# A change to a kernel

A Trainium2 kernel in raw Bass. Each change is traced through the code before it is run; then its result is given, and at the end why.

## The inputs

From the reference program:

~~~python
D_MODEL = 2048
BATCH = 1
SEQ = 256
DEPTH = 1
HEAD_DIM = 128
DIL_GROUPS = ((128, 1), (512, 4), (2048, 16))
HEADS_PER_DIL_GROUP = 4
N_HEADS_A = HEADS_PER_DIL_GROUP * len(DIL_GROUPS)
N_HEADS_B = 4
WIDTH_A = N_HEADS_A * HEAD_DIM
WIDTH_B = N_HEADS_B * HEAD_DIM
A_OUT = HEADS_PER_DIL_GROUP * HEAD_DIM
D_IN = 3 * WIDTH_A + 3 * WIDTH_B + 2 * D_MODEL
D_FF = 5632
CONV_WIDTH = 3
PLE_DIM = 256
BLOCK = 128
RMS_EPS = 1e-6
ALIBI_MAX = 8.0
DEPTH_2 = 2
CTX_LEN = 256
GRID_W = 64
EPS = 1e-6
POOL_WINDOWS = (2, 4, 8, 16)
POOL_W = D_MODEL // 2
POOL_GROUP = POOL_W // len(POOL_WINDOWS)
CONV_W = D_MODEL // 2
CONV_K = 3
EVEN_IN = 2 * POOL_W + 4 * CONV_W
HG_DK = 128
HG_HEADS = D_MODEL // HG_DK
HG_DV = D_MODEL // HG_HEADS
HG_K = HG_HEADS * HG_DK
HG_V = HG_HEADS * HG_DV
ODD_IN = 3 * HG_K + 2 * HG_V
CHUNK = 64
N_EVEN = (DEPTH_2 + 1) // 2
N_ODD = DEPTH_2 // 2
_drawn_inputs = setup_inputs
def setup_inputs(seed=0):
    out = dict(first_inputs(seed))
    for name, value in second_inputs(seed + 1).items():
        if name != "x":
            out[name + "_2"] = value
    return out
def setup_inputs(seed=0):
    import zlib
    import numpy as np
    out = dict(_drawn_inputs(seed))
    spreads = {}
    factors = {'conv_b': 6.645,
     'ctx_2': 4.322,
     'c_ctx_2': 5.385,
     'ada_b_2': 5.484,
     'post_g_2': 4.877,
     'ev_pool_scale_2': 5.483,
     'ev_conv_b_2': 33.071,
     'od_onorm_g_2': 7.424,
     'lb_logits_2': 4.428}
    for name, (base, spread) in spreads.items():
        noise = np.random.default_rng([zlib.crc32(name.encode()), seed]).standard_normal(out[name].shape)
        drawn = base * np.exp(spread * noise) if base else spread * noise
        out[name] = __import__('jax').numpy.asarray(drawn.astype(out[name].dtype))
    for name, factor in factors.items():
        out[name] = (out[name] * factor).astype(out[name].dtype)
    return out
~~~

## The kernel

This version passes the check below. Parts that the changes do not touch are left out, as marked.

~~~python
import numpy as np
import concourse.bass as bass
from concourse import mybir
F32 = mybir.dt.float32
F32R = mybir.dt.float32r
BF16 = mybir.dt.bfloat16
I32 = mybir.dt.int32
ALU = mybir.AluOpType
ACT = mybir.ActivationFunctionType
AX = mybir.AxisListType
D = 2048
T = 256
# ... lines 13 to 40 left out
class Plan:
# ... lines 42 to 90 left out
    def modulate(self, W):
        steps = [(l, pair, n) for l in range(2) for pair in range(6) for n in range(16)]
        muls = []
        for i, (l, pair, n) in enumerate(steps):
# ... lines 95 to 99 left out
            steps[i] = x
            muls += [(x, v) for v in range(x.vectors)]
        self.steps = steps
# ... lines 103 to 122 left out
        for x in steps:
            old = RING
            if x.i >= ADA_SLOTS:
                ch = self.chunks[steps[x.i - ADA_SLOTS].c]
# ... lines 127 to 439 left out
def sync(m, e):
# ... lines 441 to 444 left out
    for ch in plan.chunks:
# ... lines 446 to 453 left out
        for x in ch.loads:
            if x.i >= ADA_SLOTS:
                e.wait_ge(S("ada_mul"), plan.steps[x.i - ADA_SLOTS].count)
# ... lines 457 to 472 left out
def gpsimd(m, e):
# ... lines 474 to 510 left out
    e.wait_ge(S("ada_mul"), plan.steps[-1].count)
# ... lines 512 to 538 left out
class Tensor(Engine):
# ... lines 540 to 662 left out
        for i in range(4):
            for b in range(2):
                t = e.transpose(m.PS[4 + i // 2][:, 256 * (i % 2) + 128 * b:256 * (i % 2) + 128 * b + 128],
                                m.mt1[:, b, 128 * i:128 * i + 128], m.ident)
        t.then_inc(S("mix_t"), 1)
    def gains(self, l):
        m, S, e = self.m, self.S, self.e
        e.wait_ge(S("mods"), l + 1)
        e.transpose(m.PS[(4, 6)[l]][:, 0:128], m.G[:, :], m.ident).then_inc(S("gt"), 1)
    def attention_a(self):
        m, S, e = self.m, self.S, self.e
        G = self.plan.by["in11"]
        for n in range(8):
            h, q = divmod(n, 2)
            nk = 128 * (q + 1)
            blocks = [(g, kb) for g in range(3) for kb in range(q + 1)]
            if 0 < n < 6:
                yield
            elif n == 0:
                yield
                yield
            e.wait_ge(S(f"set{G.s}"), G.freed)
            if n:
                e.wait_ge(S("aa_y"), n)
            for g in range(3):
                t = e.matmul(m.PS[4 + g // 2][:, (g % 2) * 256:(g % 2) * 256 + nk],
                             m.qa[:, 4 * g + h, q * 128:q * 128 + 128], m.ka[:, 4 * g + h, 0:nk],
                             start=True, stop=True, skip_group_check=True)
            t.then_inc(S("aa_s"), 1)
            yield
            yield
            yield
            yield
            e.wait_ge(S("aa_p"), n + 1)
            for i, (g, kb) in enumerate(blocks):
                t = e.transpose(m.PS[4 + i // 4][:, (i % 4) * 128:(i % 4) * 128 + 128],
                                m.Sx[:, g, kb * 128:kb * 128 + 128], m.ident)
            t.then_inc(S("aa_tr"), 1)
            yield
            if n < 6:
                yield
            e.wait_ge(S("aa_pt"), n + 1)
            for i, (g, kb) in enumerate(blocks):
                c0 = (4 * g + h) * 128
                t = e.matmul(m.PS[5][:, 384:512], m.va[:, kb, c0:c0 + 128], m.PT[:, i * 128:i * 128 + 128],
                             start=i == 0, stop=i == len(blocks) - 1, skip_group_check=True)
            t.then_inc(S("aa_o"), 1)
            yield
    def attention_b(self):
        m, S, e = self.m, self.S, self.e
        tri = m.cst[:, CB["tri"]:CB["tri"] + 128]
        B = m.PS[7]
        G = self.plan.by["in11"]
        for h in range(4):
            for _ in range(2 + (h > 0)):
                yield
            e.wait_ge(S(f"set{G.s}"), G.freed)
            if h:
                e.wait_ge(S("ab_y"), h)
            e.matmul(B[:, 0:256], m.kb[:, h, 0:128], m.qb[:, h, :], start=True, stop=True, skip_group_check=True)
            e.matmul(B[:, 256:384], m.kb[:, h, 128:256], m.qb[:, h, 128:256], start=True, stop=True,
                     skip_group_check=True).then_inc(S("ab_s"), 1)
            for _ in range(5):
                yield
            e.wait_ge(S("ab_r"), h + 1)
            e.matmul(B[:, 0:256], tri, m.Rb[:, 0:256], start=True, stop=True, skip_group_check=True)
            e.matmul(B[:, 128:256], m.ones[:, :], m.Rb[:, 256:384], start=False, stop=True, skip_group_check=True)
            e.matmul(B[:, 256:384], tri, m.Rb[:, 256:384], start=False, stop=True,
                     skip_group_check=True).then_inc(S("ab_c"), 1)
            for _ in range(4):
                yield
            e.wait_ge(S("ab_q"), h + 1)
            e.matmul(B[:, 0:256], m.vb[:, 0, h * 128:h * 128 + 128], m.Z[:, 0:256], start=True, stop=True,
                     skip_group_check=True)
            e.matmul(B[:, 128:256], m.vb[:, 1, h * 128:h * 128 + 128], m.Z[:, 256:384], start=False, stop=True,
                     skip_group_check=True).then_inc(S("ab_o"), 1)
            yield
            yield
    def direction(self, j, d):
        m, S, e = self.m, self.S, self.e
# ... lines 743 to 749 stand in the diff
        def turn(h):
            e.wait_ge(S("kd"), n + 1)
            if h:
                e.wait_ge(S("scm"), 2 * n + 1)
            elif d:
                e.wait_ge(S("scm"), 2 * n)
            elif j:
                e.wait_ge(S("og"), j)
            for i in range(2):
                e.transpose(PS[4][:, i * 128:i * 128 + 128], m.hA[:, h, T + i * 128:T + i * 128 + 128], m.ident)
            e.transpose(PS[4][:, 256:384], m.KI[:, h, first * 128:first * 128 + 128], m.ident).then_inc(S("tr"), 1)
        def states(h):
            x = 2 * n + h
            e.wait_ge(S("kdT"), x + 1)
            G = self.plan.by[f"v{j}"]
            e.wait_ge(S(f"set{G.s}"), G.freed)
            e.wait_ge(S("qd"), n + 1)
            if x:
                e.wait_ge(S("ss"), x)
            else:
                e.wait_ge(S("gt_c"), 2)
            v = slice(h * 128, h * 128 + 128)
            for i in range(2):
                e.matmul(m.ds(h, 0), m.KD[:, h, i, :], m.hV[:, 2 + i, v], start=i == 0, stop=i == 1,
                         skip_group_check=True)
            e.matmul(m.ds(h, 1), m.KD[:, h, 2, :], m.hV[:, first, v], start=True, stop=True, skip_group_check=True)
            for p in range(2):
                c = slice(128 * p, 128 * p + 128)
                t = e.matmul(PS[4][:, c], m.KI[:, h, c], m.QD[:, h, c], start=True, stop=True, skip_group_check=True)
            t.then_inc(S("stm"), 1)
        def outputs(h):
            x = 2 * n + h
            e.wait_ge(S("ss"), x + 1)
            if d == 0 and h == 0 and j:
                e.wait_ge(S("ot"), j)
            for p in range(2):
                o = PS[7][:, 256 * h + 128 * p:256 * h + 128 * p + 128]
                e.matmul(o, m.QD[:, h, 128 * p:128 * p + 128], m.ST[:, h, p ^ first, :],
                         start=d == 0 and h == 0 and p == 0, stop=False, skip_group_check=True)
                t = e.matmul(o, m.SC[:, h, p, :], m.hV[:, p, h * 128:h * 128 + 128],
                             start=False, stop=d == 1, skip_group_check=True)
            t.then_inc(S("om"), 1)
        for i, step in enumerate(steps):
            for _ in range(step):
                yield
            if i == 0:
                turn(0)
            elif i == 1:
                states(0)
            elif i == 2:
                turn(1)
            elif i == 3:
                outputs(0)
                states(1)
            else:
                outputs(1)
# ... lines 806 to 812 stand in the diff
        for i in range(4):
            t = e.transpose(m.PS[4][:, 128 * i:128 * i + 128], m.OT[:, i, :], m.ident)
        t.then_inc(S("otr"), 1)
        yield
def tensor(m, e):
    S, plan = m.S, m.plan
    P = Tensor(m, e)
    e.wait_ge(S("ld_cst"), 16)
    X = P.turned(m.U)
    for g in range(12):
        P.group(f"in{g}", X)
    P.beside = [P.attention_a(), P.attention_b()]
    for g in range(8):
        P.group(f"gate{g}", X)
    P.finish()
    XA, XB = made(m.YA), made(m.YB)
    for g in range(4):
        P.group(f"ba{g}", XA)
        if g:
            P.mix(g - 1)
        P.group(f"bb{g}", XB)
    def mix():
        yield
        yield
        P.mix(3)
    P.beside = [mix()]
    X = Operand(cut(m.MIXh), cut(m.MIXl), S("mix_l"), lambda k: k // 2 + 1)
    for g in range(4):
        P.group(f"out{g}", X)
    X = P.turned(m.V)
    for g in range(2 * NUP):
        P.group(f"up{g}", X)
    X = Operand(cut(m.ACh), cut(m.ACl), S("pr_l"), lambda k: k // 2 + 1)
    for g in range(4):
        P.group(f"down{g}", X)
    X = Operand(cut(m.PF), None, S("ld_pf"), lambda k: 16)
    for g in range(4):
        P.group(f"ple{g}", X)
    def context():
        for _ in range(9):
            yield
        P.gains(0)
        yield
        yield
        yield
        e.wait_ge(S("gt_c"), 1)
        for k in range(NT):
            P.turn(m.XC, k)
            yield
    P.beside = [context()]
    e.wait_ge(S("ada_red"), 1)
    X = P.turned(m.XG)
    for g in range(4):
        P.group(f"pg{g}", X)
    P.finish()
    e.wait_ge(m.XC.s_l, m.XC.n_l + NT)
    X0 = P.turned(m.X0, False)
    X = Operand(cut(m.HCh), cut(m.HCl), X0.sem, X0.at, X0.turn, None, False)
    for j in range(4):
        P.group(f"av{j}", X, None, j > 0)
        P.group(f"bx{j}", X)
        P.group(f"pw{j}", Operand(cut(m.PLh), cut(m.PLl[j % 2]), S("pl_l"), lambda k, j=j: j + 1))
        for name in ("bc", "bb_", "bg", "ag"):
            P.group(f"{name}{j}", X)
    e.wait_ge(S("ada_red"), 2)
    X = made(m.XO)
    for g in range(4):
        P.group(f"ev{g}", X)
    P.serial = True
    XQ = P.turned(m.X1)
    works, reads = [], []
    for j in range(8):
        P.group(f"q{j}", XQ)
        if j == 0:
            first = []
            def begin():
                for _ in range(4):
                    yield
                P.gains(1)
                yield
# ... lines 893 to 932 left out
class Scalar(Engine):
# ... lines 934 to 1028 left out
            e.wait_ge(S("aa_m"), n + 1)
            e.activation(Sx[:, :, 0:nk], Sx[:, :, 0:nk], ACT.Exp, bias=st[:, 1:2],
                         accum_out=st[:, 2:3]).then_inc(S("aa_e"), 1)
            yield
            yield
            yield
            e.wait_ge(S("aa_tr"), n + 1)
            if n:
                e.wait_ge(S("aa_o"), n)
            size = 3 * (q + 1) * 128
            a = e.activation(PT[:, 0:min(size, 512)], m.PS[4][:, 0:min(size, 512)], ACT.Copy)
            if size > 512:
                a = e.activation(PT[:, 512:size], m.PS[5][:, 0:size - 512], ACT.Copy)
            a.then_inc(S("aa_pt"), 1)
            yield
            if n < 6:
                yield
            e.wait_ge(S("aa_o"), n + 1)
            e.activation(m.qa[:, h, q * 128:q * 128 + 128], m.PS[5][:, 384:512], ACT.Copy).then_inc(S("aa_y"), 1)
            yield
    def attention_b(self):
        m, S, e = self.m, self.S, self.e
        Z, E = m.Z, m.Eb
        for h in range(4):
            for _ in range(2 + (h > 0)):
                yield
            yield
            e.wait_ge(S("ab_z"), h + 1)
            e.activation(E[:, :], Z[:, :], ACT.Abs).then_inc(S("ab_a"), 1)
            e.wait_ge(S("ab_a"), 2 * h + 1)
            e.activation(E[:, :], E[:, :], ACT.Exp, scale=-1.0).then_inc(S("ab_a"), 1)
            e.wait_ge(S("ab_a"), 2 * h + 2)
            e.activation(E[:, :], E[:, :], ACT.Ln, bias=1.0).then_inc(S("ab_l"), 1)
            for _ in range(5):
                yield
            e.wait_ge(S("ab_w"), h + 1)
            e.activation(Z[:, :], Z[:, :], ACT.Exp).then_inc(S("ab_x"), 1)
            for _ in range(4):
                yield
            e.wait_ge(S("ab_o"), h + 1)
            e.activation(m.qb[:, h, :], m.PS[7][:, 0:256], ACT.Copy).then_inc(S("ab_y"), 1)
            yield
    def pooling(self, j):
        m, S, e = self.m, self.S, self.e
        yield
        yield
        e.wait_ge(S("pl_s"), j + 1)
        if j:
            e.wait_ge(S("mm"), self.plan.by[f"pw{j - 1}"].done)
        e.activation(m.PLh[:, :, :], m.PL[1 - j % 2][:, :, :], ACT.Copy).then_inc(S("pl_h"), 1)
        yield
    def direction(self, j, d):
        m, S, e = self.m, self.S, self.e
        n = 2 * j + d
        G = self.plan.by[f"zb{j}" if d else f"zf{j}"]
        e.wait_ge(S(f"set{G.s}"), G.freed)
        for h in range(2):
            k = 2 * j + h
            e.activation(m.hA[:, h, :], m.hA[:, h, :], ACT.Ln, scale=m.oms(d, k),
                         bias=m.LB[:, 16 * d + k:16 * d + k + 1]).then_inc(S("ln"), 1)
        yield
        yield
        e.wait_ge(S("dl"), n + 1)
        if n:
            e.wait_ge(S("om"), 2 * n)
            e.wait_ge(S("ss"), 2 * n)
        e.activation(m.KI[:, :, :], m.hB[:, :, 0:T], ACT.Exp, scale=-1.0)
        e.activation(m.hA[:, :, T:2 * T], m.hA[:, :, T:2 * T], ACT.Exp)
        e.activation(m.QD[:, :, :], m.hB[:, :, 0:T], ACT.Exp)
        e.activation(m.DEC[:, :].rearrange("p (h n) -> p h n", h=2), m.TS[:, :, 2 * d:2 * d + 2],
                     ACT.Exp).then_inc(S("ex"), 1)
        yield
        yield
        yield
        yield
        def turn(h):
            x = 2 * n + h
            e.wait_ge(S("tr"), x + 1)
            e.activation(m.hB[:, h, 0:384], m.PS[4][:, 0:384], ACT.Copy).then_inc(S("kdT"), 1)
        turn(0)
# ... lines 1109 to 1118 stand in the diff
        if j:
            e.wait_ge(S("otr"), j)
        else:
            e.wait_ge(S("gt_st"), 32)
        for i in range(4):
            a = e.activation(m.OT[:, i, :], m.PS[7][:, 128 * i:128 * i + 128], ACT.Square,
                             accum_out=m.SM[:, i:i + 1])
        a.then_inc(S("rq"), 1)
        e.wait_ge(S("rm"), j + 1)
        e.activation(m.SM[:, 4:8], m.SM[:, 4:8], ACT.Sqrt).then_inc(S("rr"), 1)
        yield
        yield
        e.wait_ge(S("ri"), j + 1)
        for i in range(4):
            a = e.activation(m.OT[:, i, :], m.PS[7][:, 128 * i:128 * i + 128], ACT.Copy, scale=m.SM[:, 4 + i:5 + i])
        a.then_inc(S("ot"), 1)
        yield
        e.wait_ge(S("og"), j + 1)
        e.activation(m.OH[:, 2 * j:2 * j + 2, :], m.hG[:, :, :], ACT.Copy).then_inc(S("oh"), 1)
        yield
def scalar(m, e):
    S, plan, PS = m.S, m.plan, m.PS
    P = Scalar(m, e)
    e.dma_start(m.vec[:, :], m.A["vec"]).then_inc(S("ld_vec"), 16)
    e.dma_start(m.cst[:, :], m.A["cst"][:, 0:NCB]).then_inc(S("ld_cst"), 16)
    e.wait_ge(S("init"), 2)
    P.warm()
    for n in range(8):
        j, b = divmod(n, 2)
        e.wait_ge(S(f"x{j}"), 16)
        P.square(m.na, b, j, m.H[:, b, 512 * j:512 * j + 512], m.ja)
    P.root(m.na)
    P.splits(-1)
    e.wait_ge(S("ld_vec"), 16)
    U = P.turned(m.U, lambda k: m.v("g_mix_pre", k))
    def into(t, a):
        return lambda i: t[:, a + 2 * i:a + 2 * i + 2, :]
    for g in range(12):
        G = P.chunks(f"in{g}", U, 3)
        if g == 0:
            P.bounds()
        if g < 3:
            P.plain(G, into(m.qa, 4 * g), QS)
        elif g < 6:
            P.plain(G, into(m.ka, 4 * (g - 3)), 1.0)
        elif g < 9:
            P.plain(G, lambda i, g=g: m.va[:, i, (g - 6) * 512:(g - 5) * 512], 1.0)
        elif g == 9:
            P.plain(G, into(m.qb, 0), QS)
        elif g == 10:
            P.plain(G, into(m.kb, 0), 1.0)
        else:
            P.plain(G, lambda i: m.vb[:, i, :], 1.0)
    P.beside = [P.attention_a(), P.attention_b()]
    for g in range(8):
        G = P.chunks(f"gate{g}")
        if g == 7:
            P.finish()
            P.late(m.YA, cut(m.qa), lambda k: [(S("aa_y"), 8)]).upto(3)
        P.plain(G, lambda b, g=g: m.gt[:, b, 512 * g:512 * g + 512], 1.0)
    P.late(m.YB, cut(m.qb), lambda k: [(S("ab_y"), 4)]).upto(3)
    e.wait_ge(S(f"set{G.s}"), G.freed)
    def mix(g):
        e.wait_ge(S("mix_t"), g + 1)
        for i in range(2):
            e.activation(m.MIXh[:, 4 * g + 2 * i:4 * g + 2 * i + 2, :], PS[4 + i][:, :],
                         ACT.Copy).then_inc(S("mix_h"), 1)
    def last():
        yield
        yield
        yield
        mix(3)
    for g in range(4):
        P.early(f"ba{g}")
        for i in (g, g + 4):
            x = m.gt[:, :, 512 * i:512 * i + 512]
            e.activation(x, x, ACT.Sigmoid).then_inc(S("gt_sig"), 1)
        P.chunks(f"ba{g}")
        if g:
            mix(g - 1)
# ... lines 1199 to 1295 left out
    for _ in squares(3):
# ... lines 1297 to 1435 left out
class Vector(Engine):
# ... lines 1437 to 1685 left out
    def attention_b(self):
# ... lines 1687 to 1689 left out
        for h in range(4):
            for _ in range(2 + (h > 0)):
# ... lines 1692 to 1696 left out
            yield
            e.wait_ge(S("ab_l"), h + 1)
            e.scalar_tensor_tensor(R[:, :], Z[:, :], 0.0, E[:, :], ALU.max, ALU.add).then_inc(S("ab_p"), 1)
            e.wait_ge(S("ab_p"), h + 1)
            e.tensor_tensor(Z[:, :], Z[:, :], R[:, :], ALU.subtract).then_inc(S("ab_t"), 1)
            e.tensor_tensor(R[:, :], R[:, :], ms, ALU.mult).then_inc(S("ab_r"), 1)
            yield
            yield
            yield
            e.wait_ge(S("ab_c"), h + 1)
            e.wait_ge(S("ab_t"), h + 1)
            e.tensor_tensor(Z[:, :], Z[:, :], m.PS[7][:, 0:384], ALU.subtract).then_inc(S("ab_w"), 1)
            e.wait_ge(S("ab_x"), h + 1)
            e.tensor_tensor(Z[:, :], Z[:, :], ms, ALU.mult).then_inc(S("ab_q"), 1)
            yield
            yield
            yield
            yield
            yield
    def direction(self, j, d):
        m, S, e = self.m, self.S, self.e
        n = 2 * j + d
        A, B, C = m.hA, m.hB, m.hC
        last = 0 if d else 63
        yield
        if n == 0:
            e.wait_ge(S("ld_rst"), 16)
        else:
            e.wait_ge(S("stm"), 2 * n)
        for h in range(2):
            e.wait_ge(S("ln"), 2 * n + h + 1)
            lat, ctx = (slice(T - 1, None, -1), slice(T, 2 * T)) if d else (slice(0, T), slice(2 * T - 1, T - 1, -1))
            e.tensor_tensor_scan(B[:, h, lat], m.rst[:, 0:T], A[:, h, lat], 0.0, ALU.mult, ALU.add)
            t = e.tensor_tensor_scan(B[:, h, ctx], m.rst[:, T:2 * T], A[:, h, ctx], 0.0, ALU.mult, ALU.add)
        t.then_inc(S("scan"), 1)
        e.wait_ge(S("scan"), n + 1)
        for h in range(2):
            t = e.tensor_copy(m.TS[:, h, :], m.BL[h][:, :, last])
        t.then_inc(S("ts"), 1)
        e.tensor_tensor(A[:, :, T:2 * T], B[:, :, T:2 * T], A[:, :, T:2 * T], ALU.subtract)
        e.wait_ge(S("ts"), n + 1)
        for h in range(2):
            x = m.BL[h][:, d:4:2, :]
            e.tensor_tensor(x, x, m.TS[:, h, d:4:2].unsqueeze(2).to_broadcast([128, 2, 64]), ALU.subtract)
        w = m.TS[:, :, 1 + d:2 + d]
        e.tensor_tensor(w, m.TS[:, :, 1:2], m.TS[:, :, 2:3], ALU.add).then_inc(S("dl"), 1)
        yield
        yield
        e.wait_ge(S("ex"), n + 1)
        for h in range(2):
            e.scalar_tensor_tensor(m.KI[:, h, :], C[:, h, 0:T], m.oms(d, 2 * j + h), m.KI[:, h, :],
                                   ALU.mult, ALU.mult)
            t = e.scalar_tensor_tensor(A[:, h, T:2 * T], C[:, h, T:2 * T], m.oms(d, 2 * j + h), A[:, h, T:2 * T],
                                       ALU.mult, ALU.mult)
        t.then_inc(S("kd"), 1)
        G = self.plan.by[f"q{j}"]
        e.wait_ge(S(f"set{G.s}"), G.freed)
        e.tensor_tensor(m.QD[:, :, :], m.hQ[:, :, :], m.QD[:, :, :], ALU.mult).then_inc(S("qd"), 1)
        yield
        yield
        yield
        def states(h):
            x = 2 * n + h
            e.wait_ge(S("stm"), x + 1)
            if n:
                e.wait_ge(S("om"), 2 * (n - 1) + h + 1)
            else:
                e.wait_ge(S("ld_hgm"), 16)
            ctx, step = m.DEC[:, 2 * h + d:2 * h + d + 1], m.DEC[:, 2 * h + 1 - d:2 * h + 2 - d]
            e.tensor_scalar(m.ST[:, h, 0, :], m.ds(h, 0), ctx, None, ALU.mult).then_inc(S("stp"), 1)
            e.tensor_tensor(m.SC[:, h, :, :].bitcast(I32),
                            m.PS[4][:, 0:256].bitcast(I32).rearrange("p (a b) -> p a b", a=2),
                            m.hgm[:, d, :].unsqueeze(1).to_broadcast([128, 2, 128]),
                            ALU.bitwise_and).then_inc(S("scm"), 1)
            e.wait_ge(S("stp"), 2 * x + 1)
            e.tensor_tensor(m.ST[:, h, 1, :], m.ds(h, 1), m.ST[:, h, 0, :], ALU.add).then_inc(S("stp"), 1)
            e.wait_ge(S("stp"), 2 * x + 2)
            e.tensor_scalar(m.ST[:, h, 1, :], m.ST[:, h, 1, :], step, None, ALU.mult).then_inc(S("ss"), 1)
        yield
        states(0)
# ... lines 1777 to 1794 stand in the diff
        for h in range(2):
            t = e.scalar_tensor_tensor(m.hG[:, h, :], m.PS[4][:, 256 * h:256 * h + 256], m.v("onorm", 2 * j + h),
                                       m.hG[:, h, :], ALU.mult, ALU.mult)
        t.then_inc(S("og"), 1)
        e.wait_ge(S("oh"), j + 1)
        e.tensor_tensor(m.OL[:, 2 * j:2 * j + 2, :], m.hG[:, :, :], m.OH[:, 2 * j:2 * j + 2, :].bitcast(F32),
                        ALU.subtract).then_inc(S("ol"), 1)
        yield
def vector(m, e):
    S, plan, PS = m.S, m.plan, m.PS
    P = Vector(m, e)
    e.memset(m.ones[:, :], 1.0).then_inc(S("init"), 1)
    e.memset(m.SM[:, 25:26], EPS).then_inc(S("init"), 1)
    e.memset(m.G[:, :], 0.0).then_inc(S("init"), 1)
    for i in (6, 7):
        e.memset(PS[i][:, :], 0.0).then_inc(S("bankz"), 1)
    for i in range(4):
        e.wait_ge(S(f"x{i}"), 16)
    P.total(m.na)
    P.invert(m.na)
    U = P.turned(m.U, m.H, m.na.rs, lambda k: m.v("g_mix_pre", k))
    U.begin(4)
    P.splits(-1)
    e.wait_ge(S("ld_vec"), 16)
    for g in range(12):
        P.chunks(f"in{g}", U, 3)
        if g == 0:
            P.bounds()
    e.wait_ge(S("ld_cst"), 16)
    P.beside = [P.attention_a(), P.attention_b()]
    for g in range(8):
        G = P.chunks(f"gate{g}")
    P.finish()
    P.late(m.YA, cut(m.qa)).upto(3)
    e.wait_ge(S("mm"), G.done)
    P.late(m.YB, cut(m.qb)).upto(3)
    def mix(g):
        for i in range(2):
            n = 2 * g + i
            e.wait_ge(S("mix_h"), n + 1)
            e.tensor_tensor(m.MIXl[:, 2 * n:2 * n + 2, :], PS[4 + i][:, :],
                            m.MIXh[:, 2 * n:2 * n + 2, :].bitcast(F32), ALU.subtract).then_inc(S("mix_l"), 1)
    def last():
        yield
        yield
        yield
        mix(3)
    for g in range(4):
        G = P.chunks(f"ba{g}")
        e.wait_ge(S("mm"), G.done)
        e.wait_ge(S("gt_sig"), 2 * g + 2)
        if g:
            e.wait_ge(S("mix_t"), g)
        for b in range(2):
            t = e.tensor_tensor(m.mt1[:, b, :], PS[G.base + b][:, :], m.gt[:, b, 512 * g:512 * g + 512], ALU.mult)
        t.then_inc(S(f"set{G.s}"), 1)
        if g:
            mix(g - 1)
        G2 = P.chunks(f"bb{g}")
        e.wait_ge(S("mm"), G2.done)
        for b in range(2):
            t = e.tensor_tensor(m.mt2[:, b, :], PS[G2.base + b][:, :], m.gt[:, b, D + 512 * g:D + 512 * g + 512],
                                ALU.mult)
        t.then_inc(S(f"set{G2.s}"), 1)
    P.beside = [last()]
    def rows(name, nm, g, Y, gb, blocks=2):
        G = P.chunks(name)
        if g < 3:
            P.gain(G, g, Y, gb, blocks)
        else:
            P.final(G, nm, Y, gb)
        return G
    def residuals(name, Y, H, rs):
        e.wait_ge(S("yg"), P.n_yg)
        e.wait_ge(*P.freed)
        for n in range(8):
            P.residual(name, Y, H, rs, n)
    e.wait_ge(S("ld_gb"), 16)
    for g in range(4):
        rows(f"out{g}", m.nb, g, m.Yw, lambda b: m.gb_b)
# ... lines 1875 to 1927 left out
    def context():
        for _ in range(6):
# ... lines 1930 to 1936 left out
        for _ in range(4):
# ... lines 1938 to 2102 left out
def build(nc, A):
    m = Memory(nc, A)
    with nc.Block() as block:
        @block.sync
        def _(e):
            sync(m, e)
        @block.scalar
        def _(e):
            scalar(m, e)
        @block.vector
        def _(e):
            vector(m, e)
        @block.tensor
        def _(e):
            tensor(m, e)
        @block.gpsimd
        def _(e):
# ... lines 2120 to 2182 left out
~~~

## The check

Each version is built for the chip and then run in the instruction-level simulator with its race detector on. The run must end, and the outputs must be finite and agree with the reference within bounds. A version can fail by a data race, a semaphore race, a deadlock, NaN or inf, wrong values, a read of memory that it has not written, or a refusal by the build. The simulator fills memory that was never written with NaN and refuses most reads of bytes that still belong to an earlier tile.

## Change 1, to the kernel above

~~~diff
--- before.py
+++ after.py
@@ -743,7 +743,7 @@
         n = 2 * j + d
         PS = m.PS
         if n == 15:
-            steps = (6, 1, 1, 1, 2)
+            steps = (6, 1, 1, 1, 1)
         else:
             steps = (9 if n else 10, 2 if d else 3, 2, 2, 3)
         first = d
@@ -806,7 +806,7 @@
         yield
     def readout(self, j):
         m, S, e = self.m, self.S, self.e
-        for _ in range(3 if j == 7 else 6):
+        for _ in range(1 if j == 7 else 6):
             yield
         e.wait_ge(S("ot"), j + 1)
         e.wait_ge(S("scm"), 4 * j + 4)
@@ -1109,10 +1109,8 @@
         yield
         yield
         turn(1)
-        yield
-        yield
-        yield
-        yield
+        for _ in range(1 if n == 15 else 4):
+            yield
     def readout(self, j):
         m, S, e = self.m, self.S, self.e
         e.wait_ge(S("om"), 4 * j + 4)
@@ -1777,18 +1775,16 @@
         yield
         yield
         states(1)
-        yield
-        yield
-        yield
+        for _ in range(1 if n == 15 else 3):
+            yield
     def readout(self, j):
         m, S, e = self.m, self.S, self.e
         e.wait_ge(S("rq"), j + 1)
         e.tensor_scalar(m.SM[:, 4:8], m.SM[:, 0:4], 1.0 / 128, EPS, ALU.mult, ALU.add).then_inc(S("rm"), 1)
         e.wait_ge(S("rr"), j + 1)
         e.reciprocal(m.SM[:, 4:8], m.SM[:, 4:8]).then_inc(S("ri"), 1)
-        yield
-        yield
-        yield
+        for _ in range(2 if j == 7 else 3):
+            yield
         e.wait_ge(S("otr"), j + 1)
         G = self.plan.by[f"g{j}"]
         e.wait_ge(S(f"set{G.s}"), G.freed)
~~~

### Trace

1. Hunks in order.
 - Tensor `direction`, n == 15: the last entry of `steps` goes from 2 to 1, so `outputs(1)` is issued one yield earlier. Touches PS[7], `m.QD`, `m.ST`, `m.SC`, `om`.
 - Tensor `readout`, j == 7: leading yields 3 to 1. Touches PS[4], `m.OT`, `ot`, `scm`, `otr`.
 - Scalar `direction`: yields after `turn(1)` become 1 at n == 15, still 4 elsewhere. Moves the scalar readout.
 - Vector `direction`: yields after `states(1)` become 1 at n == 15, still 3 elsewhere.
 - Vector `readout`: yields before the `otr` wait become 2 at j == 7, still 3 elsewhere. Touches PS[4], `hG`, `og`.

2. Does any count change? No wait or increment is added or removed. For n = 0 and n = 7 every loop has its former length (4 on scalar, 3 on vector, 6 in the tensor readout). Only j = 7, d = 1 and the readout after it move.

3. `outputs(1)` at n = 15 has x = 31 and waits for `ss` >= 32. That increment is on `states(1)`'s last `tensor_scalar`. It waits for `stp` >= 64, which requires all 64 `stp` increments, two per call over 32 calls. `ST` is therefore complete. `SC` is written between the two `stp` writers on the same vector queue. Is its completion covered by `ss`? The final `tensor_scalar` follows the `SC` write and two semaphore waits. The Trainium skill's VectorE page says that a semaphore or one intervening DVE op removes the same-engine stale read, and describes the drain before a held op. The printed relation between `scm` and `outputs` does not depend on the removed yield: the tensor instructions `states(1)` then `outputs(1)` and their waits are identical. The removed yield carried no instruction of this generator.

4. Could the tensor readout overwrite PS[4] too early? It waits for `scm` >= 4*7 + 4 = 32, the last mask read of PS[4][:, 0:256]. It also waits for `ot` >= 8, which follows the scalar reads of PS[7]. Scalar copied PS[4][:, 0:384] in `turn(1)`, earlier on its own queue, and `states(1)` on tensor had waited for `kdT` >= 32 before writing. The four transposes cover columns 0 to 511. Both readers are closed by counts, not by placement.

5. Could scalar read PS[7] early? `e.wait_ge(S("om"), 4 * j + 4)` is 32 at j = 7. The increments are one per `outputs`, 2 per direction, 16 directions: 32 exactly. Tensor is then done with bank 7, so the `Square` passes see finished sums and there is no bank clash. For j = 7 scalar also waits `otr` >= 7 before reusing `OT`.

6. The statistics chain: scalar increments `rq` to 8; vector waits 8 and increments `rm`; scalar waits `rm` >= 8 and increments `rr`; vector waits `rr` >= 8 and increments `ri`; scalar waits `ri` >= 8. The SM columns are handed over by counts. Vector's read of PS[4] waits `otr` >= 8 and the freed count for `g7`. `OH` and `OL` follow `og` and `oh`. Data stay ordered however early the pieces are placed.

7. What remains is a cycle through queue placement. Yields before each piece, counted from the start of direction 15:
 - Tensor: `turn(0)` 6, `states(0)` 7, `turn(1)` 8, `outputs(0)`/`states(1)` 9, `outputs(1)` 10 (was 11).
 - Tensor readout: 11 (was 14).
 - Scalar: `ex` 2, `turn(0)` 6, `turn(1)` 8, readout 9 (was 12), `ot` 11 (was 14), `og` wait 12 (was 15).
 - Vector: `states(0)` 7, `states(1)` 9, readout 10 (was 12), `otr` wait 12 (was 15).

8. Scalar at 9 now waits for `om` from tensor at 10 and for `rm` from vector at 10; before, 12 waited for tensor 11 and vector 12. Does that close a cycle? It would need tensor or vector main work between 9 and 10 to depend on scalar main work queued behind its readout, such as freeing a PSUM set. For the middle trip n = 7, tensor reaches `turn(0)` after 9 yields and scalar after 6, so the engines' yields are not one common clock and the raw numbers do not prove a cycle. The driver that starts these generators and the groups after `g7` are left out, so no such dependency can be shown.

9. The rest of the handshake keeps its direction: tensor readout 11 needs `ot` at scalar 11, vector `otr` at 12 needs tensor 11, scalar `og` at 12 needs vector 12, and vector `oh` needs the following scalar step. Within the generators this is acyclic: `om`, `rq`, `rm`, `rr`, `ri`, `ot`, `otr`, `og`, `oh`, `ol`. If the remainder is drained together, it completes.

10. Weighing: the memory accesses are closed by unchanged counts, the riskiest being the earlier transposes into PS[4], closed by `ot` >= 8 with `scm` >= 32. The scalar readout moved before its producers' slots is the one place that could hang, through lines left out. The printed lines show no cycle, no new semaphore ambiguity and no changed arithmetic. The forecast is a pass, with deadlock as the main alternative.

Verdict before the run: it passes the check (chance of passing: 70 in 100).

### Result

The version deadlocked.

~~~text
DeadlockException: Deadlock detected!
simulate(): machine quiescent with 11 timeline(s) still parked — deadlock:
  Core 0: DVE waits for ACT, ACT waits for DVE.
  Core 0: DVE is stuck at I-11461 (TensorTensor, kernel.py:1442): hi (Sem133) is 810 and must be >= 811. ACT I-6567 (Activation, kernel.py:944) would add 1, but comes 2 instructions after I-6564, where ACT is stuck; 17 more instructions would add to it.
  Core 0: ACT is stuck at I-6564 (Activation, kernel.py:1126): rm (Sem191) is 7 and must be >= 8. DVE I-11463 (TensorScalarPtr, kernel.py:1783) would add 1, but comes 1 instruction after I-11461, where DVE is stuck.
  Core 0: PL is stuck at I-29798 (EventSemaphore, just after kernel.py:520): barrier_Pool_Activation_PE_DVE_SP_gather (Sem96) is 0 and must be >= 4. ACT I-29789 (Drain, just after kernel.py:963) would add 1, but comes 63 instructions after I-6564, where ACT is stuck; 3 more instructions would add to it.
  Core 0: PE is stuck at I-29471 (EventSemaphore, just before kernel.py:814): ot (Sem194) i
~~~

## Trying a fix

The message answers the question step 8 left open. ACT stands at I-6564, the readout's `Sqrt`, with `rm` 7 of 8. The eighth `rm` is DVE I-11463, behind I-11461, which needs `hi` 811. ACT I-6567 would supply it, two instructions behind the `Sqrt`. That activation is likely main work between yields 9 and 10; its driver is left out. Before the change both readouts began at 12; `range(1 if n == 15 else 4)` puts scalar at 9, vector at 10. The PE line, cut at `ot`, shows tensor already in its readout. A repair must start both readouts at 10. Delaying scalar keeps vector's shortening; one inner yield fewer at j == 7 keeps `ot` at 11 and the `og` wait at 12, matching the other engines.

~~~diff
--- before.py
+++ after.py
@@ -1110,5 +1110,5 @@
         yield
         turn(1)
-        for _ in range(1 if n == 15 else 4):
+        for _ in range(2 if n == 15 else 4):
             yield
     def readout(self, j):
@@ -1125,6 +1125,6 @@
         e.wait_ge(S("rm"), j + 1)
         e.activation(m.SM[:, 4:8], m.SM[:, 4:8], ACT.Sqrt).then_inc(S("rr"), 1)
-        yield
-        yield
+        for _ in range(1 if j == 7 else 2):
+            yield
         e.wait_ge(S("ri"), j + 1)
         for i in range(4):
~~~

Scalar should issue the activation for `hi` 811 before its readout, so vector can pass I-11461 and supply `rm` 8. The failing run had already passed the `om` wait and brought tensor to `ot`. Later pieces keep their former alignment: `ot` 11 with tensor 11, vector `otr` 12, scalar `og` 12. No count or memory size changes. The remaining risk is left-out main work between scalar 9 and 11 that needs tensor beyond its `ot` wait; a pass is more likely. Chance of passing: 80 in 100.

The patched version passed the check.

The run confirms that the deadlock is gone (the patched version was not run on a chip). The patch cures the fault and gives up one yield of the scalar readout's earlier start. The hunk before the `ri` wait was not tested alone. "A repair must start both readouts at 10" is too strong: both at 9 would match as well. "`ot` 11 with tensor 11" is off by one: tensor's `direction` ends with a `yield` after `outputs(1)`, so the tensor readout stands at 12 (15 before the change), one slot after `ot`, as it did before. That the `hi` activation lies between yields 9 and 10 was a guess at left-out lines.

## Why change 1 failed

The rule, from the message and the in-order queues: an instruction cannot pass a blocked one ahead of it. The Trainium skill's PSUM page calls the ScalarE and VectorE queues strict FIFO, so a chip would hang as well (not run). Before the change the equal slots of the two readouts, 8+4 on scalar and 9+3 on vector, protected the `rm` hand-over.

The trace in hindsight. Step 8 went wrong. It found the right place and asked the right question, then set it aside because tensor's `turn(0)` at 9 and scalar's at 6 for n = 7 are not one clock. That compares the wrong pair. Scalar and vector readouts stand at 8+4 = 12 and 9+3 = 12 for every other readout, and step 7's own numbers for these two show that match broken at n = 15. The printed `mix` functions show a dependency of this form: ACT writes `MIXh` and increments `mix_h`, and vector waits for it before subtracting.

Step 9 tested only the generators' own semaphores, so "acyclic" left out the main stream. Its "If the remainder is drained together, it completes" was assumed. Step 7 left out the `yield` that ends tensor's `direction`: the tensor readout is at 12 (was 15), not 11 (was 14), and step 9 repeats the 11. The reported cycle does not turn on that number. Step 3 also leaned on a rule about same-engine stale reads for `SC`, which tensor reads; that does not settle a cross-engine hand-over. The message reports no fault there, and the patched version passed with those lines unchanged.

To carry over. When yields are added to or removed from interleaved generators on in-order engines, count the slot of each side of every back-and-forth handshake. Where the two slots have moved against each other, check whether main-stream work run between them waits on the engine that is blocked.
